# A change to a kernel

A Trainium2 kernel in raw Bass. Each change is traced through the code before it is run; then its result is given, and at the end why.

## The inputs

From the reference program:

~~~python
D_MODEL = 1024
BATCH = 1
SEQ = 256
DEPTH = 1
HEAD_DIM = 64
SCALE = HEAD_DIM ** -0.5
NSA_HEADS = 8
NSA_GROUPS = 2
NSA_HPG = NSA_HEADS // NSA_GROUPS
CMP_LEN = 32
CMP_STRIDE = 16
CMP_HIDDEN = 128
SEL_BLOCK = 64
SEL_TOPN = 8
WINDOW = 256
WIN_QBLOCK = 128
MOBA_HEADS = 4
MOBA_BLOCK = 256
MOBA_TOPK = 3
MEM_LEN = 256
MEM_HEADS = 4
GATHER_QCHUNK = 32
N_BRANCHES = 3
D_FF = -(-8 * D_MODEL // (3 * 256)) * 256
REL_BUCKETS = 32
REL_MAX_DIST = 128
N_BIAS_HEADS = NSA_HEADS + MOBA_HEADS
RMS_EPS = 1e-6
NEG_INF = -1e30
FORCE_SCORE = 1e4
NSA_Q_W = NSA_HEADS * HEAD_DIM
NSA_KV_W = NSA_GROUPS * HEAD_DIM
NSA_GATE_W = NSA_HEADS * 3
MOBA_W = MOBA_HEADS * HEAD_DIM
MEM_W = MEM_HEADS * HEAD_DIM
SPLIT_SIZES = (NSA_Q_W,) + (NSA_KV_W,) * 6 + (NSA_GATE_W,) + (MOBA_W,) * 3 + (MEM_W,) + (D_MODEL,) * N_BRANCHES
IN_WIDTH = sum(SPLIT_SIZES)
kernel_name = 'hybrid_nsa_moba_memory_block'
_drawn_inputs = setup_inputs
def setup_inputs(seed: int = 0) -> dict:
    key = jax.random.key(seed)
    ks = jax.random.split(key, 24)
    def nrm(k, shape, scale):
        return jax.random.normal(k, shape, jnp.float32) * scale
    def gain(k):
        return 1.0 + 0.05 * jax.random.normal(k, (DEPTH, D_MODEL), jnp.float32)
    return {
        'x': nrm(ks[0], (BATCH, SEQ, D_MODEL), 1.0),
        'mem': nrm(ks[1], (BATCH, MEM_LEN, D_MODEL), 1.0),
        'rel_bias': nrm(ks[2], (REL_BUCKETS, N_BIAS_HEADS), 0.1),
        'pre_mix_g': gain(ks[3]),
        'mem_norm_g': gain(ks[4]),
        'post_mix_g': gain(ks[5]),
        'w_in': nrm(ks[6], (DEPTH, D_MODEL, IN_WIDTH), D_MODEL ** -0.5),
        'cmp_pos_k': nrm(ks[7], (DEPTH, CMP_LEN, HEAD_DIM), 0.02),
        'cmp_w1_k': nrm(ks[8], (DEPTH, CMP_LEN * HEAD_DIM, CMP_HIDDEN), (CMP_LEN * HEAD_DIM) ** -0.5),
        'cmp_w2_k': nrm(ks[9], (DEPTH, CMP_HIDDEN, HEAD_DIM), CMP_HIDDEN ** -0.5),
        'cmp_pos_v': nrm(ks[10], (DEPTH, CMP_LEN, HEAD_DIM), 0.02),
        'cmp_w1_v': nrm(ks[11], (DEPTH, CMP_LEN * HEAD_DIM, CMP_HIDDEN), (CMP_LEN * HEAD_DIM) ** -0.5),
        'cmp_w2_v': nrm(ks[12], (DEPTH, CMP_HIDDEN, HEAD_DIM), CMP_HIDDEN ** -0.5),
        'w_mem_kv': nrm(ks[13], (DEPTH, D_MODEL, 2 * MEM_W), D_MODEL ** -0.5),
        'w_nsa_o': nrm(ks[14], (DEPTH, NSA_Q_W, D_MODEL), NSA_Q_W ** -0.5),
        'w_moba_o': nrm(ks[15], (DEPTH, MOBA_W, D_MODEL), MOBA_W ** -0.5),
        'w_mem_o': nrm(ks[16], (DEPTH, MEM_W, D_MODEL), MEM_W ** -0.5),
        'w_mix_out': nrm(ks[17], (DEPTH, D_MODEL, D_MODEL), D_MODEL ** -0.5),
        'pre_ffn_g': gain(ks[18]),
        'post_ffn_g': gain(ks[19]),
        'w_ffn_gate': nrm(ks[20], (DEPTH, D_MODEL, D_FF), D_MODEL ** -0.5),
        'w_ffn_up': nrm(ks[21], (DEPTH, D_MODEL, D_FF), D_MODEL ** -0.5),
        'w_ffn_down': nrm(ks[22], (DEPTH, D_FF, D_MODEL), D_FF ** -0.5),
    }
def setup_inputs(seed=0):
    import zlib
    import numpy as np
    out = dict(_drawn_inputs(seed))
    spreads = {}
    factors = {'mem_norm_g': 2.885, 'cmp_pos_k': 64.0, 'cmp_pos_v': 14.984, 'rel_bias': 3.505}
    for name, (base, spread) in spreads.items():
        noise = np.random.default_rng([zlib.crc32(name.encode()), seed]).standard_normal(out[name].shape)
        drawn = base * np.exp(spread * noise) if base else spread * noise
        out[name] = __import__('jax').numpy.asarray(drawn.astype(out[name].dtype))
    for name, factor in factors.items():
        out[name] = (out[name] * factor).astype(out[name].dtype)
    return out
~~~

## The kernel

This version passes the check below. Parts that the changes do not touch are left out, as marked.

~~~python
from contextlib import ExitStack
import concourse.bass as bass
from concourse import mybir
F32 = mybir.dt.float32
F32R = mybir.dt.float32r
ALU = mybir.AluOpType
ACT = mybir.ActivationFunctionType
AX = mybir.AxisListType.X
P = 128
SEQ = 256
TILES = SEQ // P
D = 1024
KD = D // P
HD = 64
SCALE = HD ** -0.5
NSA_H, GROUPS, HPG = 8, 2, 4
# ... lines 17 to 19 left out
NCMP = (SEQ - CMP_LEN) // CMP_STRIDE + 1
# ... lines 21 to 23 left out
KF = D_FF // P
EPS = 1e-6
MASKED = -1e30
C_Q, C_KC, C_VC, C_KS, C_VS, C_KW, C_VW, C_GN = 0, 512, 640, 768, 896, 1024, 1152, 1280
C_QM, C_KM, C_VM, C_QX, C_GATES = 1304, 1560, 1816, 2072, 2328
ATT_W = C_GATES
# ... lines 30 to 36 stand in the diff
UNITS = U_DOWN + 2 * KF // 4
V_GATE, V_MOBA, V_MEM, V_GATE_NSA, V_NSA, V_MIX, V_GU, V_DOWN = 24, 40, 42, 44, 52, 56, 2 * U_GU, 2 * U_DOWN
FFN_PARTS = [[V_GU + 9, V_GU + 10, V_GU + 11, V_GU + 12], [V_GU + 13, V_GU + 14]]
# ... lines 40 to 42 left out
QK_BATCHES = [("compress", 0), ("q", Q_NSA), ("q", Q_NSA + 2), ("k", K_SEL), ("q", Q_MOBA), ("k", K_MOBA), ("k", K_MEM), ("q", Q_MEM)]
QK_COMPRESS, QK_LAST = 0, 7
G_W, MASK_W = 384, 127
G_ROOM = 64
# ... lines 47 to 63 left out
    return job + 1 if job < CMP_SLOT - 1 else job + 2
def ring(v):
    w = v - V_GU
# ... lines 67 to 74 stand in the diff
    memf = a["mem"][0].rearrange("(t p) d -> p t d", p=P)
    gxt, memt = a["gx"], a["memt"].rearrange("(k p) n -> p k n", p=P)
    outf = out[0].rearrange("(t p) d -> p t d", p=P)
# ... lines 78 to 82 left out
    with ExitStack() as ctx:
        def sb(name, shape, dt=F32, stack=ctx):
            return stack.enter_context(nc.sbuf_tensor(name, shape, dt))
        def psum(name, shape):
            return ctx.enter_context(nc.psum_tensor(name, shape, F32))
        def sem(name):
            return ctx.enter_context(nc.semaphore(name))
# ... lines 90 to 101 stand in the diff
        eps = sb("eps", [P, 1])
        ssq = sb("ssq", [P, 8, TILES])
        part = sb("part", [P, 2, 2, TILES])
        rstd = sb("rstd", [P, 8, TILES])
        small = sb("small", [P, 48])
        with ExitStack() as s:
            memh = sb("memh", [P, KD, SEQ], F32R, s)
            with ExitStack() as early:
                memt0 = sb("memt0", [P, KD, SEQ], F32, early)
            meml = sb("meml", [P, KD, SEQ], F32R, s)
# ... lines 112 to 117 left out
        late = ExitStack()
# ... lines 119 to 154 left out
        with late:
            ah = sb("ah", [P, KF, SEQ], F32R, late)
            al = sb("al", [P, KF, SEQ], F32R, late)
# ... lines 158 to 165 stand in the diff
        sbank = psum("sbank", [P, 2, 512])
        ptb = psum("ptb", [P, 512])
        ob = psum("ob", [P, 512])
        quad = [sbank[:, 0], sbank[:, 1], ptb[:], ob[:]]
        loaded = [sem(f"loaded{i}") for i in range(RAW)]
        hi_done = sem("hi_done")
        lo_done = sem("lo_done")
        mm_done = sem("mm_done")
        acc0_done = sem("acc0_done")
        ev = [sem("ev0"), sem("ev1")]
        xd, xsd, memd, memtd = sem("xd"), sem("xsd"), sem("memd"), sem("memtd")
        xtd = [sem(f"xtd{i}") for i in range(5)]
        constd = sem("constd")
        sub0d, sub2d = [sem(f"sub0d{i}") for i in range(2)], sem("sub2d")
        posd, biasd, cmpd, gpostd = sem("posd"), sem("biasd"), sem("cmpd"), sem("gpostd")
        grow_done, g_stored, tb_d = sem("grow_done"), sem("g_stored"), sem("tb_d")
        out_d = sem("out_d")
        zeroed = sem("zeroed")
        dve_c = sem("dve_c")
        ssq_done, root_done, rstd_done = sem("ssq_done"), sem("root_done"), sem("rstd_done")
        tp_done, th_done, tl_done = sem("tp_done"), sem("th_done"), sem("tl_done")
        eps_set, bias_row = sem("eps_set"), sem("bias_row")
        xh_done, xl_done, memh_done, meml_done = sem("xh_done"), sem("xl_done"), sem("memh_done"), sem("meml_done")
        tbc_done = sem("tbc_done")
        qk_pe, qk_ev = sem("qk_pe"), [sem("qk_ev0"), sem("qk_ev1")]
        cmp_pos, cmp_g, cmp_pe, cmp_dve, cmp_act = sem("cmp_pos"), sem("cmp_g"), sem("cmp_pe"), sem("cmp_dve"), sem("cmp_act")
        s_done, x_done, e_done, r_done, p_done = (sem("s_done"), sem("x_done"), sem("e_done"), sem("r_done"),
                                                  sem("p_done"))
        t_done, te_done, pv_done = sem("t_done"), sem("te_done"), sem("pv_done")
        oh_done, ol_done = sem("oh_done"), sem("ol_done")
# ... lines 196 to 204 stand in the diff
            return c - SLICE if c >= SLICE else 3 * SLICE + c
        def prob_cols(kind, t):
            if kind == "mem":
                return 256 * t, 256 * t + 256
            return (0, 128) if t == 0 else (128, 384)
        def turned_pairs(beta):
            kind, first = QK_BATCHES[beta]
            return (qt if kind == "q" else kt)[:, first:first + 2, :]
        def qk_bank(beta):
            bank = ob[:] if beta == QK_LAST else sbank[:, beta % 2]
            return bank.rearrange("p (a n) -> p a n", a=2)
        def compress_bank(kv):
            return (sbank[:, 0], ptb[:])[kv][:, 0:SEQ]
# ... lines 218 to 220 left out
        def half_rows(side):
            return slice(HD * side, HD * side + HD)
        def pair_queries(dst, src):
            return (dst.rearrange("p (i g d) -> p g i d", g=GROUPS, i=HPG),
# ... lines 225 to 249 stand in the diff
                else:
                    load.then_inc(loaded[1], 32)
            plain(2, w_in, 0, SLICE)
            plain(3, w_in, 4, SLICE)
            sp.dma_start(x0[:], xf).then_inc(xd, 16)
            def projection(b):
                w, c, width = (w_memkv, 0, SLICE) if b == B_MEMKV else \
                    (w_in, SLICE * min(b, B_MEMKV), ATT_TAIL if b == B_TAIL else SLICE)
                for half in range(2):
                    plain(2 * b + half, w, 4 * half, c, width)
            projection(2)
            sp.wait_ge(grow_done, 2)
            sp.dma_start(g_scratch, grow[:]).then_inc(g_stored, 16)
            sp.dma_start(memt0[:], memt).then_inc(memtd, 16)
            projection(3)
            sp.dma_start(mems[:], memf).then_inc(memd, 16)
# ... lines 266 to 282 left out
            for n in range(2):
                for half in range(2):
                    plain(u, w_mix, 4 * half, SLICE * n)
                    u += 1
            def gate_up(i, j):
                for half in range(2):
                    u, slot = U_GU + 2 * i + half, (2 * j + half) % RAW
# ... lines 290 to 299 stand in the diff
                for c in (0, 2):
                    n, k = divmod(4 * j + c, KF)
                    cut.append((raw[:, u % RAW, c:c + 2, :], w_down[:, k:k + 2, SLICE * n:SLICE * n + SLICE]))
                unit(u, u % RAW, cut)
            for t in range(TILES):
                for n in range(2):
                    c = slice(SLICE * n, SLICE * n + SLICE)
                    sp.wait_ge(fin_done[n], t + 1)
                    sp.dma_start(outf[:, t, c], xs[:, t, c]).then_inc(out_d, 16)
            sp.wait_ge(out_d, 16 * 4)
        @block.gpsimd
        def _(pool):
# ... lines 312 to 330 left out
            for t, seen in ((0, 7), (1, NCMP)):
                src = tb[:, 0:NSA_H, 96 + P * t:97 + P * t]
# ... lines 333 to 337 left out
            for n, (kind, *_r) in enumerate(jobs):
                pool.wait_ge(r_done, n + 1)
                for t in range(TILES):
                    lo, hi = prob_cols(kind, t)
                    ins = nc.gpsimd.tensor_scalar(sx[:, n % 2, lo:hi], sx[:, n % 2, lo:hi], jst[:, 4, n, t:t + 1], 1.0,
                                                  ALU.mult, ALU.mult)
# ... lines 344 to 346 left out
            nc.gpsimd.dma_start(gpost[:], bass.AP(a["post_mix_g"].tensor, 0, [[0, P], [1, D]])).then_inc(gpostd, 16)
            for t in range(TILES):
                pool.wait_ge(ev[t], B_MIX + 2)
# ... lines 350 to 365 stand in the diff
                elif k in (4, 5):
                    act.wait_ge(sub2d, 16)
                else:
                    act.wait_ge(loaded[k // 4], 32)
                nc.scalar.activation(wh[:, ring(k // 2), k % 2], raw[:, k // 4, k % 4], ACT.Copy).then_inc(hi_done, 1)
# ... lines 371 to 378 stand in the diff
                    act.wait_ge(acc0_done, b + 1)
                else:
                    act.wait_ge(mm_done, v_last + 1)
            def round_hi(r, j):
                act.wait_ge(tp_done, 4 * (r - 2) + j + 1)
                bank = quad[j]
                if r == 3:
                    t, k0 = j // 2, 4 * (j % 2)
                    for kk in range(4):
                        g = 2 * KD + k0 + kk
                        ins = nc.scalar.activation(xh[:, k0 + kk, P * t:P * t + P], bank[:, P * kk:P * kk + P], ACT.Copy,
                                                   scale=gcol[:, g:g + 1])
# ... lines 391 to 396 left out
            def x_hi(k):
                act.wait_ge(xtd[k if k < 2 else 1 + k // 2], 16)
                nc.scalar.activation(xh[:, k], xt0[:, k], ACT.Copy, scale=gcol[:, KD + k:KD + k + 1]).then_inc(xh_done, 1)
            def mem_hi(k):
                nc.scalar.activation(memh[:, k], memt0[:, k], ACT.Copy, scale=gcol[:, k:k + 1]).then_inc(memh_done, 1)
            def roots(i, t0=0, t1=TILES):
                nc.scalar.activation(small[:, 2 * i + t0:2 * i + t1], ssq[:, i, t0:t1], ACT.Sqrt, bias=eps[:],
                                     scale=1.0 / D).then_inc(root_done, 1)
# ... lines 405 to 407 left out
            split[0] = IN_PIECES
            def squares_of(i, src, t):
                nc.scalar.activation(src[:, t], src[:, t], ACT.Square, accum_out=ssq[:, i, t:t + 1]).then_inc(ssq_done, 1)
            hi_to(6)
            act.wait_ge(xd, 16)
            act.wait_ge(eps_set, 1)
            squares_of(1, x0, 0)
            act.wait_ge(ssq_done, 2)
# ... lines 416 to 422 stand in the diff
                    dst, i, w = kvm[:, 0, :], 0, SLICE
                else:
                    w, c = width(v_last), pat_col(SLICE * min(b, B_MEMKV))
                    dst, i = pat[:, 0, c:c + w], 1
                src = acc[:, b % 2, 0, 0:w]
                if b == B_ATT:
                    dst, src = pair_queries(dst, src)
                nc.scalar.activation(dst, src, ACT.Copy, scale=rstd[:, i, 0:1]).then_inc(ev[0], 1)
            def evac_qk(beta):
                act.wait_ge(qk_pe, beta + 1)
                nc.scalar.activation(turned_pairs(beta), qk_bank(beta), ACT.Copy).then_inc(qk_ev[beta % 2], 1)
            evac_cols(0)
            def compress_input(kv):
                bank = compress_bank(kv)
                for g in range(GROUPS):
                    for jj in range(2):
                        src = bank[HD * g:HD * g + HD, jj:jj + 1]
# ... lines 440 to 472 left out
            nc.scalar.activation(gsig[:], pat[:, :, pat_col(C_GN):pat_col(C_GN) + 3 * NSA_H], ACT.Tanh,
                    scale=0.5).then_inc(cmp_act, 1)
# ... lines 475 to 481 left out
            nc.scalar.activation(xc[:, :, :, 0:NCMP], xc[:, :, :, 0:NCMP], ACT.Exp, scale=SCALE).then_inc(cmp_act, 1)
            def evac_gate(b, v_last):
                for t in range(TILES):
                    act.wait_ge(ev[t], b)
                    wait_block(b, t, v_last)
                    c = D + SLICE * (b - B_GATE) if b < B_MOBA else SLICE * (b - B_GATE_NSA)
                    nc.scalar.activation(gates[:, t, c:c + SLICE], acc[:, b % 2, t], ACT.Tanh,
                                         scale=rstd[:, 4, t:t + 1]).then_inc(ev[t], 1)
            def evac_pt(n):
# ... lines 491 to 493 left out
                nc.scalar.activation(turned[n % 6], ptb[:].rearrange("p (t q) -> p t q", t=2), ACT.Copy).then_inc(te_done, 1)
            def evac_o(n):
                if ends_group(n):
                    p, count = group_output(n)
                    act.wait_ge(pv_done, n // 4 + 1)
# ... lines 499 to 505 stand in the diff
                if n < JOBS:
                    kind = jobs[n][0]
                    act.wait_ge(x_done, n + 1)
                    src = sbank if kind == "mem" else sx
                    if n >= 2:
                        act.wait_ge(t_done, t_count(n - 2))
                    for t in range(TILES):
                        lo, hic = prob_cols(kind, t)
                        ins = nc.scalar.activation(sx[:, n % 2, lo:hic], src[:, n % 2, lo:hic], ACT.Exp,
                                                   bias=jst[:, 1, n, t:t + 1], scale=SCALE,
# ... lines 516 to 525 left out
                if n == 23:
                    evac_gate(B_GATE_NSA, V_GATE + n)
            hi_to(V_NSA - 1 + AHEAD)
            evac_gate(B_GATE_NSA + 1, V_NSA - 1)
            hi_to(V_NSA + 2 + AHEAD)
            for j in range(2):
                round_hi(2, j)
            hi_to(V_MIX + AHEAD)
            for j in range(2, 4):
                round_hi(2, j)
            nc.scalar.preload_act_table(ACT.Sqrt)
            def squares(i, n, t, b, v_last):
# ... lines 538 to 544 stand in the diff
                squares(0, 0, t, B_MIX, V_MIX + 3)
            hi_to(V_GU + 1)
            squares(0, 1, 0, B_MIX + 1, V_MIX + 7)
            act.wait_ge(sum_done, 1)
            roots(2, 0, 1)
            hi_to(V_GU + 3)
            round_hi(3, 0)
            hi_to(V_GU + 4)
# ... lines 553 to 556 left out
            hi_to(V_GU + 5)
            for j in (2, 3):
                round_hi(3, j)
            hi_to(V_GU + AHEAD + 3)
            for n in range(2):
                act.wait_ge(x1_done[n], 2)
            for t in range(TILES):
                nc.scalar.activation(yb[:, t], xs[:, t], ACT.Square, accum_out=ssq[:, 3, t:t + 1]).then_inc(ssq_done, 1)
            act.wait_ge(ssq_done, 6)
# ... lines 566 to 604 stand in the diff
                hi_to(v_last + FFN_AHEAD)
                for t in range(TILES):
                    squares(1, n, t, B_DOWN + n, v_last)
                    if n:
                        act.wait_ge(sum_done, 3 + t)
                        roots(4, t, t + 1)
# ... lines 611 to 620 stand in the diff
                                        ALU.subtract).then_inc(lo_done, 1)
# ... lines 622 to 628 stand in the diff
                chain[0] += 1
                ins.then_inc(dve_c, 1)
                dve.wait_ge(dve_c, chain[0])
            def wait_block(b, t, v_last):
                if t == 0:
                    dve.wait_ge(acc0_done, b + 1)
                else:
                    dve.wait_ge(mm_done, v_last + 1)
            def round_lo(r, j):
                dve.wait_ge(th_done, 4 * (r - 2) + j + 1)
                bank = quad[j]
                if r == 3:
                    t, k0 = j // 2, 4 * (j % 2)
# ... lines 642 to 669 left out
            nc.vector.tensor_scalar(grow[:, MASK_W:MASK_W + SEQ], ob[0:BIAS_H, 0:SEQ], 1.0 / SCALE, None,
                                    ALU.mult).then_inc(grow_done, 1)
            nc.vector.memset(grow[:, 0:MASK_W], MASKED / SCALE)
            nc.vector.memset(grow[:, MASK_W + SEQ:G_W], 0.0).then_inc(grow_done, 1)
            def squares_of(i, src, t):
                nc.vector.tensor_tensor_reduce(out=src[:, t], in0=src[:, t], in1=src[:, t], scale=1.0, scalar=0.0, op0=ALU.mult,
                                               op1=ALU.add, accum_out=ssq[:, i, t:t + 1]).then_inc(ssq_done, 1)
            lo_to(6)
# ... lines 678 to 680 left out
            reciprocals(1, 1)
            dve.wait_ge(rstd_done, 1)
# ... lines 683 to 689 stand in the diff
                else:
                    w, c = width(v_last), pat_col(SLICE * min(b, B_MEMKV))
                    dst, i = pat[:, 1, c:c + w], 1
                src = acc[:, b % 2, 1, 0:w]
                if b == B_ATT:
                    dst, src = pair_queries(dst, src)
                nc.vector.tensor_scalar(dst, src, rstd[:, i, 1:2], None, ALU.mult).then_inc(ev[1], 1)
            def compress_input_v():
                bank = compress_bank(1)
                dve.wait_ge(qk_pe, QK_COMPRESS + 1)
                for g in range(GROUPS):
                    for jj in range(2):
                        src = bank[HD * g:HD * g + HD, jj:jj + 1]
# ... lines 703 to 771 left out
            def merge(b):
                c = SLICE * (b % 2)
                branch = {B_MOBA: 1, B_MEM: 2, B_NSA: 0}[b - b % 2]
                v_last = {B_MOBA: V_MOBA, B_MEM: V_MEM}[b - b % 2] + b % 2 if b < B_NSA else V_NSA + 2 * (b - B_NSA) + 1
# ... lines 776 to 792 left out
            for n in range(JOBS + 2):
# ... lines 794 to 839 left out
                if n >= 2 and ends_group(n - 2):
                    p, count = group_output(n - 2)
                    dve.wait_ge(oh_done, (n - 2) // 4 + 1)
                    nc.vector.tensor_tensor(ol[:, p:p + count, :], ob[:, 0:256 * count].rearrange("p (a n) -> p a n", a=count),
                                            oh[:, p:p + count, :].bitcast(F32), ALU.subtract).then_inc(ol_done, 1)
            merge(B_NSA)
            lo_to(V_NSA + 2 + AHEAD)
# ... lines 847 to 849 left out
            lo_to(V_MIX + AHEAD)
            for j in range(2, 4):
# ... lines 852 to 859 stand in the diff
                                        ALU.add).then_inc(sum_done, 1)
            def norm(t, root_count, slot, c):
                dve.wait_ge(root_done, root_count)
                nc.vector.reciprocal(rstd[:, slot, t:t + 1], small[:, c + t:c + t + 1]).then_inc(rstd_done, 1)
                dve.wait_ge(rstd_done, root_count)
            def add_residual(i, t, n, slot, signal):
                cols = slice(SLICE * n, SLICE * n + SLICE)
                dve.wait_ge(ev[t], B_MIX + 1 + 2 * i + n)
                nc.vector.scalar_tensor_tensor(xs[:, t, cols], yb[:, t, cols], rstd[:, slot, t:t + 1], xs[:, t, cols],
                                               ALU.mult, ALU.add).then_inc(signal[n], 1)
# ... lines 870 to 882 left out
            lo_to(V_GU + 4)
# ... lines 884 to 887 left out
            lo_to(V_GU + 5)
# ... lines 889 to 892 left out
            lo_to(V_GU + AHEAD + 3)
            dve.wait_ge(root_done, 5)
# ... lines 895 to 929 stand in the diff
                gain(1, 0, t, B_DOWN)
            lo_to(V_DOWN + 21)
# ... lines 932 to 937 left out
        @block.tensor
        def _(pe):
            def product(bank, h, l, k, t, slot, s, w, first, last):
                c = slice(P * t, P * t + P)
# ... lines 942 to 944 left out
            def sub(v, slot, parity, h, l, k0, w, first, last):
                pe.wait_ge(lo_done, v + 1 + IN_PIECES)
                for t in range(TILES):
                    for s in range(2):
                        ins = product(acc[:, parity, t], h, l, k0 + s, t, slot, s, w,
                                      first and s == 0, last and s == 1)
                    if t == 0 and last:
                        ins.then_inc(acc0_done, 1)
                ins.then_inc(mm_done, 1)
            def free_acc(b):
                if b < 2:
                    return
                for t in range(TILES):
                    pe.wait_ge(ev[t], b - 1)
# ... lines 959 to 966 left out
            def first_block(after):
                for k in range(PIECES):
                    slot, s = ring(k // 2), k % 2
# ... lines 970 to 1001 left out
            def transpose_bank(r, j, src):
                bank = quad[j]
                if r == 3:
                    t, k0 = j // 2, 4 * (j % 2)
# ... lines 1006 to 1019 left out
            def qk_batch(beta, blocks_ready, sources):
# ... lines 1021 to 1030 left out
                for i, src in enumerate(sources):
                    dst = compress_bank(i) if beta == QK_COMPRESS else qk_bank(beta)[:, i]
# ... lines 1033 to 1200 left out
            def first_ffn_block():
# ... lines 1202 to 1209 left out
                def low(t, i):
# ... lines 1211 to 1214 left out
                    if t == 1:
                        ins.then_inc(mm_done, 1)
                    elif i == 3:
                        ins.then_inc(acc0_done, 1)
# ... lines 1219 to 1227 left out
                for half in range(2):
                    for i in (2 * half, 2 * half + 1):
                        high(1, i)
                    if half == 0:
# ... lines 1232 to 1256 stand in the diff
            ffn_body(2, 0, False)
            with nc.tensor.Fori(0, (GU_BLOCKS - 3) // 2) as it:
# ... lines 1259 to 1272 stand in the diff
    dist = np.arange(SEQ)
    exact = BUCKETS // 2
    safe = np.maximum(dist, 1).astype(np.float32)
# ... lines 1276 to 1308 left out
~~~

## The check

Each version is built for the chip and then run in the instruction-level simulator with its race detector on. The run must end, and the outputs must be finite and agree with the reference within bounds. A version can fail by a data race, a semaphore race, a deadlock, NaN or inf, wrong values, a read of memory that it has not written, or a refusal by the build. The simulator fills memory that was never written with NaN and refuses most reads of bytes that still belong to an earlier tile. The race detector takes semaphore waits and drains, with what follows from them, as order. Queue order serves between TensorE's matmuls and transposes, except in the row-tile case below; on another engine it does not order a compute instruction's write after an earlier compute instruction's read, whatever the distance. It also counts as data races, when nothing orders them, two engines on one PSUM bank and 32-partition quadrant, reads included; two matmuls from different row tiles of one tiling mode into one bank and quadrant; and two Pool instructions in which different Q7 cores both read or both write the same 16 partitions, the cores being counted from each operand's start partition. A wait on an engine's compute instruction covers its earlier compute instructions. Most reads of SBUF or PSUM bytes last written under another tensor's name are refused, padding included.

## Change 1, to the kernel above

~~~diff
--- before.py
+++ after.py
@@ -30,7 +30,7 @@
 SLICE = 512
 ATT_TAIL = ATT_W - 4 * SLICE
 RAW, SUBS, FFN_SUBS, IN_PIECES = 4, 6, 4, 4
-AHEAD, FFN_AHEAD = SUBS - 1, FFN_SUBS - 1
+FRONT_AHEAD, AHEAD, FFN_AHEAD = 3, SUBS - 1, FFN_SUBS - 1
 B_ATT, B_MEMKV, B_TAIL, B_GATE, B_MOBA, B_MEM, B_GATE_NSA, B_NSA, B_MIX, B_GU, B_DOWN = 0, 4, 5, 6, 10, 12, 14, 16, 18, 20, 31
 GU_BLOCKS, GU_W = 11, 256
 U_GU, U_DOWN = 32, 54
@@ -67,8 +67,19 @@
     return w % SUBS if w < 2 * SUBS else w % FFN_SUBS
 def last_user(v):
     return v - SUBS if v - V_GU < 2 * SUBS + FFN_SUBS else v - FFN_SUBS
+def unit_of(v):
+    w = v - V_GU
+    if 4 <= w < 4 * GU_BLOCKS:
+        return U_GU + w // 4 * 2 + w % 2, w % 4 // 2
+    return v // 2, v % 2
+def is_features(v):
+    return 4 <= v - V_GU < 4 * GU_BLOCKS
+def holds_features(u):
+    return not isinstance(u, int) or U_GU + 2 <= u < U_DOWN
 def look_ahead(n):
-    return AHEAD - 1 if n < 6 else AHEAD
+    return min(AHEAD, max(FRONT_AHEAD - 1, n - 1))
+def hi_look_ahead(n):
+    return min(AHEAD, max(FRONT_AHEAD, n))
 def build_layer(nc, a, out, g_scratch):
     jobs = job_plan()
     xf = a["x"][0].rearrange("(t p) d -> p t d", p=P)
@@ -90,12 +101,12 @@
         raw = sb("raw", [P, RAW, 4, SLICE])
         wh = sb("wh", [P, SUBS, 2, SLICE], F32R)
         wl = sb("wl", [P, SUBS, 2, SLICE], F32R)
-        xh = sb("xh", [P, KD, SEQ], F32R)
         with ExitStack() as early:
-            gx = sb("gx", [P, G_ROOM + KD * SEQ], F32, early)
+            gx = sb("gx", [P, G_ROOM + KD * 2 * SEQ], F32, early)
         sb("gains", [P, G_ROOM])
-        xl = sb("xl", [P, KD, SEQ], F32R)
-        gcol, xt0 = gx[:, 0:3 * KD], gx[:, G_ROOM:].rearrange("p (k n) -> p k n", k=KD)
+        xlh = sb("xlh", [P, KD, 2, SEQ], F32R)
+        xl, xh = xlh[:, :, 0, :], xlh[:, :, 1, :]
+        gcol, xt0 = gx[:, 0:3 * KD], gx[:, G_ROOM:].rearrange("p (k h n) -> p k h n", k=KD, h=2)[:, :, 0, :]
         const0 = sb("const0", [P, P + TILES + GROUPS * NCMP])
         add_groups = const0[:, P + TILES:]
         ident, row_any = const0[:, 0:P], const0[:, P:P + TILES]
@@ -158,8 +169,9 @@
             yb = sb("yb", [P, TILES, D], F32, late)
             with ExitStack() as early:
                 tmp = sb("tmp", [P, TILES, SLICE], F32, early)
-            silu = sb("silu", [P, TILES, GU_W], F32, late)
-            act_tok = sb("act_tok", [P, TILES, GU_W], F32, late)
+            glu = sb("glu", [P, TILES, 2, GU_W], F32, late)
+            silu, act_tok = glu[:, :, 0, :], glu[:, :, 1, :]
+            rowr = sb("rowr", [P, SEQ], F32, late)
             xs = sb("xs", [P, TILES, D], F32, late)
             gpost = sb("gpost", [P, D], F32, late)
         acc = psum("acc", [P, 2, TILES, 512])
@@ -196,9 +208,19 @@
         silu_done, prod_done, at_done, ah_done, al_done = (sem("silu_done"), sem("prod_done"), sem("at_done"),
                                                            sem("ah_done"), sem("al_done"))
         y_done, m_done = sem("y_done"), sem("m_done")
+        rowr_pe, rowr_done, gate_done = sem("rowr_pe"), sem("rowr_done"), sem("gate_done")
+        copy_done, halves_done = sem("copy_done"), sem("halves_done")
         x1_done, fin_done = [sem("x1_done0"), sem("x1_done1")], [sem("fin_done0"), sem("fin_done1")]
         sq_done, sum_done, scaled = sem("sq_done"), sem("sum_done"), sem("scaled")
         block = ctx.enter_context(nc.Block())
+        def x_columns(k0, k1):
+            return gxt[:, G_ROOM + SEQ * k0:G_ROOM + SEQ * k1].rearrange("p (k n) -> p k n", n=SEQ)
+        def raw_part(slot, part, features):
+            if features:
+                return raw[:, slot].rearrange("p k (g c n) -> p k g c n", g=2, c=2)[:, :, :, part, :]
+            return raw[:, slot, 2 * part:2 * part + 2, :]
+        def part_of(tile, slot):
+            return tile[:, slot].rearrange("p a (b g n) -> p (a b) g n", b=2, g=2)
         def width(v):
             return ATT_TAIL if v // 4 == B_TAIL else SLICE
         def pat_col(c):
@@ -225,25 +247,24 @@
                     src.rearrange("p (g i d) -> p g i d", g=GROUPS, i=HPG))
         @block.sync
         def _(sp):
-            def free_slot(u):
+            def free_slot(u, half):
                 if isinstance(u, int) and u < RAW:
                     return
                 d = u - RAW
-                sp.wait_ge(lo_done, 4 * d + 4 if isinstance(d, int) and d < 2 else 2 * d + 6)
+                freed_at = 4 * d + 4 if isinstance(d, int) and d < 2 else 2 * d + (7 if holds_features(d) and half == 0 else 6)
+                sp.wait_ge(lo_done, freed_at)
             def unit(u, slot, parts):
-                free_slot(u)
+                free_slot(u, slot % 2)
                 for dst, src in parts:
                     sp.dma_start(dst, src).then_inc(loaded[slot], 32 // len(parts))
             def plain(u, src, k0, c0, w=SLICE):
                 unit(u, u % RAW, [(raw[:, u % RAW, :, 0:w], src[:, k0:k0 + 4, c0:c0 + w])])
-            def x_columns(k0, k1):
-                return slice(G_ROOM + SEQ * k0, G_ROOM + SEQ * k1)
             for s in range(2):
                 sp.dma_start(raw[:, 0, s], w_in[:, s, 0:SLICE]).then_inc(sub0d[s], 16)
             sp.dma_start(raw[:, 0, 2:4], w_in[:, 2:4, 0:SLICE]).then_inc(loaded[0], 32)
             for half in range(2):
                 k = 4 + 2 * half
-                sp.dma_start(gx[:, x_columns(k, k + 2)], gxt[:, x_columns(k, k + 2)]).then_inc(xtd[3 + half], 16)
+                sp.dma_start(xt0[:, k:k + 2], x_columns(k, k + 2)).then_inc(xtd[3 + half], 16)
                 load = sp.dma_start(raw[:, 1, 2 * half:2 * half + 2], w_in[:, k:k + 2, 0:SLICE])
                 if half == 0:
                     load.then_inc(sub2d, 16)
@@ -290,10 +311,11 @@
                     unit(u, slot, [(raw[:, slot, :, GU_W * c:GU_W * c + GU_W],
                                     w[:, 4 * half:4 * half + 4, bass.ds(i * GU_W, GU_W)])
                                    for c, w in enumerate((w_gate, w_up))])
-            gate_up(0, 0)
-            with nc.sync.Fori(0, (GU_BLOCKS - 1) // 2) as it:
+            for i in range(3):
+                gate_up(i, i % 2)
+            with nc.sync.Fori(0, (GU_BLOCKS - 3) // 2) as it:
                 for j in range(2):
-                    gate_up(it * 2 + (1 + j), 1 - j)
+                    gate_up(it * 2 + (3 + j), 1 - j)
             for j in range(2 * KF // 4):
                 u = U_DOWN + j
                 cut = []
@@ -350,16 +372,18 @@
             nc.gpsimd.dma_start(gpost[:], bass.AP(a["post_ffn_g"].tensor, 0, [[0, P], [1, D]])).then_inc(gpostd, 16)
         @block.scalar
         def _(act):
-            for i, (k0, k1) in enumerate(((0, 1), (1, 2), (2, 4))):
-                cols = slice(G_ROOM + SEQ * k0 if k0 else 0, G_ROOM + SEQ * k1)
-                nc.scalar.dma_start(gx[:, cols], gxt[:, cols]).then_inc(xtd[i], 16)
+            nc.scalar.dma_start(gx[:, 0:G_ROOM + SEQ], gxt[:, 0:G_ROOM + SEQ]).then_inc(xtd[0], 16)
+            for i, (k0, k1) in ((1, (1, 2)), (2, (2, 4))):
+                nc.scalar.dma_start(xt0[:, k0:k1], x_columns(k0, k1)).then_inc(xtd[i], 16)
             nc.scalar.preload_act_table(ACT.Sqrt)
             split = [0]
-            def hi(v, k, slot, half, w, first_load, user):
+            def hi(v, k, slot, part, w, first_load, user, features):
                 act.wait_ge(loaded[slot], first_load)
                 if not (isinstance(user, int) and user < 0):
                     act.wait_ge(mm_done, user + 1)
-                nc.scalar.activation(wh[:, k, :, 0:w], raw[:, slot, 2 * half:2 * half + 2, 0:w], ACT.Copy).then_inc(hi_done, 1)
+                src = raw_part(slot, part, features)
+                dst = part_of(wh, k) if features else wh[:, k, :, 0:w]
+                nc.scalar.activation(dst, src if features else src[:, :, 0:w], ACT.Copy).then_inc(hi_done, 1)
             def first_hi(k):
                 if k < 2:
                     act.wait_ge(sub0d[k], 16)
@@ -371,8 +395,8 @@
             def hi_to(v_end):
                 while split[0] <= min(v_end, 2 * UNITS - 1):
                     v = split[0]
-                    u = v // 2
-                    hi(v, ring(v), u % RAW, v % 2, width(v), 32 * (u // RAW + 1), last_user(v))
+                    u = unit_of(v)[0]
+                    hi(v, ring(v), u % RAW, unit_of(v)[1], width(v), 32 * (u // RAW + 1), last_user(v), is_features(v))
                     split[0] += 1
             def wait_block(b, t, v_last):
                 if t == 0:
@@ -416,7 +440,7 @@
             roots(1)
             def evac_cols(b):
                 v_last = 4 * b + 3
-                hi_to(v_last + AHEAD)
+                hi_to(v_last + FRONT_AHEAD)
                 act.wait_ge(rstd_done, 2 if b >= B_MEMKV else 1)
                 wait_block(b, 0, v_last)
                 if b == B_MEMKV:
@@ -499,7 +523,7 @@
                     nc.scalar.activation(oh[:, p:p + count, :], ob[:, 0:256 * count].rearrange("p (a n) -> p a n", a=count),
                                          ACT.Copy).then_inc(oh_done, 1)
             for n in range(JOBS + 2):
-                hi_to(V_GATE + n + AHEAD)
+                hi_to(V_GATE + n + hi_look_ahead(n))
                 if n == CMP_SLOT:
                     act.wait_ge(t_done, CMP_SLOT)
                     nc.scalar.activation(pct[:], ptb[:], ACT.Copy).then_inc(te_done, 1)
@@ -538,7 +562,7 @@
                 wait_block(b, t, v_last)
                 if n:
                     act.wait_ge(sq_done, 4 * i + 2)
-                nc.scalar.activation(tmp[:, t], acc[:, b % 2, t], ACT.Square,
+                nc.scalar.activation(tmp[:, t], acc[:, b % 2, t], ACT.Square, scale=rstd[:, 3, t:t + 1] if i else 1.0,
                         accum_out=part[:, i, n, t:t + 1]).then_inc(sq_done, 1)
             hi_to(V_MIX + 3 + AHEAD)
             for t in range(TILES):
@@ -566,39 +590,64 @@
             roots(3)
             nc.scalar.preload_act_table(ACT.Silu)
             def ffn_hi(i, j, s):
+                block, w = divmod(FFN_AHEAD + s, 4)
+                parity = (j + block) % 2
                 v = V_GU + FFN_AHEAD + s + 4 * i
-                vj = FFN_AHEAD + s + 4 * j
-                hi(v, vj % FFN_SUBS, (vj // 2) % RAW, vj % 2, SLICE, ((V_GU + vj) // 2 // RAW + 1) * 32 + (i - j) * 16, v - FFN_SUBS)
-            def ffn_ah(i):
-                act.wait_ge(at_done, i + 1)
-                nc.scalar.activation(ah[:, bass.ds(i * 2, 2), :], ptb[:], ACT.Copy).then_inc(ah_done, 1)
-            def ffn_act(i, j, first, parts=None):
+                hi(v, w % FFN_SUBS, 2 * parity + w % 2, w // 2, SLICE, (U_GU // RAW + 1) * 32 + (i + (block - parity)) * 16, v - FFN_SUBS, True)
+            def silu_tokens():
+                for t in range(TILES):
+                    if t == 0:
+                        act.wait_ge(acc0_done, B_GU + 1)
+                    else:
+                        act.wait_ge(mm_done, V_GU + 4)
+                    nc.scalar.activation(silu[:, t], acc[:, B_GU % 2, t, 0:GU_W], ACT.Silu,
+                                         scale=rstd[:, 3, t:t + 1]).then_inc(silu_done, 1)
+            def ah_turned():
+                act.wait_ge(at_done, 1)
+                nc.scalar.activation(ah[:, 0:2, :], ptb[:], ACT.Copy).then_inc(ah_done, 1)
+            def second_halves(i, c):
+                act.wait_ge(mm_done, i * 4 + (V_GU + 2 * c + 2))
+                if not isinstance(i, int) or i > 1:
+                    act.wait_ge(al_done, 2 * i + (c - 2))
+                nc.scalar.activation(glu[:, c], acc[:, 1 - c, :, SEQ:2 * SEQ], ACT.Copy).then_inc(copy_done, 1)
+            def silu_features(i, c):
+                act.wait_ge(gate_done, 2 * i + (c - 1))
+                nc.scalar.activation(silu[:, c], silu[:, c], ACT.Silu).then_inc(silu_done, 1)
+            def ah_features(i, c):
+                act.wait_ge(prod_done, 2 * i + (c + 1))
+                nc.scalar.activation(ah[:, bass.ds(i * 2 + c, 1), :], act_tok[:, c:c + 1], ACT.Copy).then_inc(ah_done, 1)
+            def ffn_act(i, j, parts=None):
                 for s in range(4):
+                    block, c = (i - 1, 1) if s < 2 else (i, 0)
+                    if s % 2 == 0:
+                        second_halves(block, c)
                     if parts is None:
                         ffn_hi(i, j, s)
                     elif s < len(parts):
                         hi_to(parts[s])
-                    if s == 2 and not first:
-                        ffn_ah(i - 1)
-                for t in range(TILES):
-                    if t == 0:
-                        act.wait_ge(acc0_done, i + (B_GU + 1))
-                    else:
-                        act.wait_ge(mm_done, i * 4 + (V_GU + 4))
-                    if not first:
-                        act.wait_ge(prod_done, i * 2 + (t - 1))
-                    nc.scalar.activation(silu[:, t], acc[:, j % 2, t, 0:GU_W], ACT.Silu,
-                            scale=rstd[:, 3, t:t + 1]).then_inc(silu_done, 1)
+                    (silu_features, ah_features)[s % 2](block, c)
             act.wait_ge(rstd_done, 5)
-            ffn_act(0, 0, True, ())
-            ffn_act(1, 1, False, FFN_PARTS[0])
-            ffn_act(2, 0, False, FFN_PARTS[1])
+            silu_tokens()
+            hi_to(FFN_PARTS[0][1])
+            act.wait_ge(rowr_pe, 1)
+            nc.scalar.activation(rowr[:], sbank[:, 0, 0:SEQ], ACT.Copy).then_inc(rowr_done, 1)
+            ah_turned()
+            second_halves(1, 0)
+            hi_to(FFN_PARTS[0][2])
+            silu_features(1, 0)
+            hi_to(FFN_PARTS[0][3])
+            ah_features(1, 0)
+            ffn_act(2, 0, FFN_PARTS[1])
             with nc.scalar.Fori(0, (GU_BLOCKS - 3) // 2) as it:
                 for j in range(2):
-                    ffn_act(it * 2 + (3 + j), 1 - j, False)
+                    ffn_act(it * 2 + (3 + j), 1 - j)
             split[0] = V_GU + 4 * GU_BLOCKS + FFN_AHEAD
+            second_halves(GU_BLOCKS - 1, 1)
+            hi_to(V_DOWN + FFN_AHEAD)
+            silu_features(GU_BLOCKS - 1, 1)
+            hi_to(V_DOWN + 1 + FFN_AHEAD)
+            ah_features(GU_BLOCKS - 1, 1)
             hi_to(V_DOWN + 2 + FFN_AHEAD)
-            ffn_ah(GU_BLOCKS - 1)
             nc.scalar.preload_act_table(ACT.Sqrt)
             for n in range(2):
                 v_last = V_DOWN + 11 * n + 10
@@ -611,10 +660,14 @@
         @block.vector
         def _(dve):
             split = [0]
-            def lo(v, k, slot, half, w):
+            def lo(v, k, slot, part, w, features):
                 dve.wait_ge(hi_done, v + 1 + IN_PIECES)
-                nc.vector.tensor_tensor(wl[:, k, :, 0:w], raw[:, slot, 2 * half:2 * half + 2, 0:w],
-                                        wh[:, k, :, 0:w].bitcast(F32), ALU.subtract).then_inc(lo_done, 1)
+                src = raw_part(slot, part, features)
+                if features:
+                    nc.vector.tensor_tensor(part_of(wl, k), src, part_of(wh, k).bitcast(F32), ALU.subtract).then_inc(lo_done, 1)
+                else:
+                    nc.vector.tensor_tensor(wl[:, k, :, 0:w], src[:, :, 0:w], wh[:, k, :, 0:w].bitcast(F32),
+                                            ALU.subtract).then_inc(lo_done, 1)
             def first_lo(k):
                 dve.wait_ge(hi_done, k + 1)
                 nc.vector.tensor_tensor(wl[:, ring(k // 2), k % 2], raw[:, k // 4, k % 4], wh[:, ring(k // 2), k % 2].bitcast(F32),
@@ -622,7 +675,7 @@
             def lo_to(v_end):
                 while split[0] <= min(v_end, 2 * UNITS - 1):
                     v = split[0]
-                    lo(v, ring(v), v // 2 % RAW, v % 2, width(v))
+                    lo(v, ring(v), unit_of(v)[0] % RAW, unit_of(v)[1], width(v), is_features(v))
                     split[0] += 1
             chain = [0]
             def link(ins):
@@ -683,7 +736,7 @@
             link(nc.vector.tensor_scalar(rstd[:, 4, :], rstd[:, 1, :], 0.5, None, ALU.mult))
             def evac_cols(b):
                 v_last = 4 * b + 3
-                lo_to(v_last + AHEAD)
+                lo_to(v_last + FRONT_AHEAD)
                 wait_block(b, 1, v_last)
                 if b == B_MEMKV:
                     dst, i, w = kvm[:, 1, :], 0, SLICE
@@ -852,8 +905,11 @@
                 round_lo(2, j)
             def gain(i, n, t, b0):
                 dve.wait_ge(sq_done, 4 * i + 2 * n + t + 1)
-                nc.vector.tensor_tensor(yb[:, t, SLICE * n:SLICE * n + SLICE], acc[:, (b0 + n) % 2, t],
-                                        gpost[:, SLICE * n:SLICE * n + SLICE], ALU.mult).then_inc(ev[t], 1)
+                y, bank, g = yb[:, t, SLICE * n:SLICE * n + SLICE], acc[:, (b0 + n) % 2, t], gpost[:, SLICE * n:SLICE * n + SLICE]
+                if i:
+                    nc.vector.scalar_tensor_tensor(y, bank, rstd[:, 3, t:t + 1], g, ALU.mult, ALU.mult).then_inc(ev[t], 1)
+                else:
+                    nc.vector.tensor_tensor(y, bank, g, ALU.mult).then_inc(ev[t], 1)
             def sum_halves(i, t):
                 dve.wait_ge(sq_done, 4 * i + 2 + t + 1)
                 nc.vector.tensor_tensor(ssq[:, 2 * i + 2, t:t + 1], part[:, i, 0, t:t + 1], part[:, i, 1, t:t + 1],
@@ -895,35 +951,58 @@
             reciprocals(3, 3)
             dve.wait_ge(rstd_done, 5)
             def ffn_lo(i, j, s):
-                vj = FFN_AHEAD + s + 4 * j
-                lo(V_GU + FFN_AHEAD + s + 4 * i, vj % FFN_SUBS, (vj // 2) % RAW, vj % 2, SLICE)
-            def ffn_al(i):
-                dve.wait_ge(ah_done, i + 1)
-                nc.vector.tensor_tensor(al[:, bass.ds(i * 2, 2), :], ptb[:].rearrange("p (k n) -> p k n", k=2),
-                                        ah[:, bass.ds(i * 2, 2), :].bitcast(F32), ALU.subtract).then_inc(al_done, 1)
-            def ffn_dve(i, j, first, parts=None):
+                block, w = divmod(FFN_AHEAD + s, 4)
+                lo(V_GU + FFN_AHEAD + s + 4 * i, w % FFN_SUBS, 2 * ((j + block) % 2) + w % 2, w // 2, SLICE, True)
+            def products_tokens():
+                for t in range(TILES):
+                    dve.wait_ge(silu_done, t + 1)
+                    nc.vector.tensor_tensor(act_tok[:, t], acc[:, B_GU % 2, t, GU_W:2 * GU_W], silu[:, t],
+                                            ALU.mult).then_inc(prod_done, 1)
+            def al_turned():
+                dve.wait_ge(ah_done, 1)
+                nc.vector.tensor_tensor(al[:, 0:2, :], ptb[:].rearrange("p (k n) -> p k n", k=2),
+                                        ah[:, 0:2, :].bitcast(F32), ALU.subtract).then_inc(al_done, 1)
+            def sums_features(i, c):
+                dve.wait_ge(copy_done, 2 * i + (c - 1))
+                nc.vector.tensor_tensor(glu[:, c], acc[:, 1 - c, :, 0:SEQ], glu[:, c], ALU.add).then_inc(halves_done, 1)
+                dve.wait_ge(halves_done, 2 * i + (c - 1))
+                nc.vector.tensor_tensor(silu[:, c], silu[:, c], rowr[:], ALU.mult).then_inc(gate_done, 1)
+            def products_features(i, c):
+                dve.wait_ge(silu_done, 2 * i + (c + 1))
+                nc.vector.tensor_tensor(act_tok[:, c], act_tok[:, c], silu[:, c], ALU.mult).then_inc(prod_done, 1)
+            def al_features(i, c):
+                dve.wait_ge(ah_done, 2 * i + c)
+                nc.vector.tensor_tensor(al[:, bass.ds(i * 2 + c, 1), :], act_tok[:, c:c + 1], ah[:, bass.ds(i * 2 + c, 1), :].bitcast(F32),
+                                        ALU.subtract).then_inc(al_done, 1)
+            def ffn_dve(i, j, parts=None):
                 for s in range(4):
+                    block, c = (i - 1, 1) if s < 2 else (i, 0)
+                    if s % 2 == 0:
+                        sums_features(block, c)
                     if parts is None:
                         ffn_lo(i, j, s)
                     elif s < len(parts):
                         lo_to(parts[s])
-                    if s == 2 and not first:
-                        ffn_al(i - 1)
-                for t in range(TILES):
-                    dve.wait_ge(silu_done, i * 2 + (t + 1))
-                    if not first:
-                        dve.wait_ge(at_done, i)
-                    nc.vector.scalar_tensor_tensor(act_tok[:, t], acc[:, j % 2, t, GU_W:2 * GU_W], rstd[:, 3, t:t + 1],
-                                                   silu[:, t], ALU.mult, ALU.mult).then_inc(prod_done, 1)
-            ffn_dve(0, 0, True, ())
-            ffn_dve(1, 1, False, FFN_PARTS[0])
-            ffn_dve(2, 0, False, FFN_PARTS[1])
+                    (products_features, al_features)[s % 2](block, c)
+            products_tokens()
+            lo_to(V_GU + 4 + FFN_AHEAD + 1)
+            al_turned()
+            dve.wait_ge(rowr_done, 1)
+            sums_features(1, 0)
+            lo_to(FFN_PARTS[0][2])
+            products_features(1, 0)
+            lo_to(FFN_PARTS[0][3])
+            al_features(1, 0)
+            ffn_dve(2, 0, FFN_PARTS[1])
             with nc.vector.Fori(0, (GU_BLOCKS - 3) // 2) as it:
                 for j in range(2):
-                    ffn_dve(it * 2 + (3 + j), 1 - j, False)
+                    ffn_dve(it * 2 + (3 + j), 1 - j)
             split[0] = V_GU + 4 * GU_BLOCKS + FFN_AHEAD
-            lo_to(V_DOWN + 2 + FFN_AHEAD)
-            ffn_al(GU_BLOCKS - 1)
+            sums_features(GU_BLOCKS - 1, 1)
+            lo_to(V_DOWN + FFN_AHEAD)
+            products_features(GU_BLOCKS - 1, 1)
+            lo_to(V_DOWN + 1 + FFN_AHEAD)
+            al_features(GU_BLOCKS - 1, 1)
             dve.wait_ge(gpostd, 32)
             lo_to(V_DOWN + 10 + FFN_AHEAD)
             for t in range(TILES):
@@ -1232,25 +1311,40 @@
                         new_x_bank(1, 1)
                     for i in (2 * half, 2 * half + 1):
                         low(1, i)
+            def features_sub(v, slot, c, half):
+                pe.wait_ge(lo_done, v + 1 + IN_PIECES)
+                h, l = part_of(wh, slot), part_of(wl, slot)
+                for gu in range(2):
+                    for kk in range(4):
+                        k = 4 * half + kk
+                        nc.tensor.matmul(acc[:, 1 - c, gu], h[:, kk, gu], xlh[:, k].rearrange("p h n -> p (h n)"),
+                                         start=(k == 0), stop=False)
+                        ins = nc.tensor.matmul(acc[:, 1 - c, gu, SEQ:2 * SEQ], l[:, kk, gu], xh[:, k], start=False, stop=(k == KD - 1))
+                ins.then_inc(mm_done, 1)
             def ffn_body(i, j, first):
-                if first:
-                    free_acc(B_GU + 1)
-                else:
-                    pe.wait_ge(prod_done, i * 2 - 2)
                 for s in range(4):
+                    if first and s == 0:
+                        free_acc(B_GU + 1)
+                    elif first and s == 2:
+                        pe.wait_ge(prod_done, 2)
+                    elif s % 2 == 0:
+                        pe.wait_ge(halves_done, 2 * i + (s // 2 - 3))
                     slot = ring(4 * i + V_GU + s) if isinstance(i, int) else s
-                    sub(i * 4 + (V_GU + s), slot, j, xh, xl, 2 * s, SLICE, s == 0, s == 3)
-                    if s == 1:
-                        ffn_turn_at(i)
-            def ffn_turn_at(i):
-                pe.wait_ge(prod_done, i * 2)
-                if not isinstance(i, int) or i > 1:
-                    pe.wait_ge(al_done, i - 1)
-                for kk in range(2):
-                    for t in range(TILES):
-                        ins = nc.tensor.transpose(ptb[:, 256 * kk + P * t:256 * kk + P * t + P],
-                                                  act_tok[:, t, P * kk:P * kk + P], ident)
-                ins.then_inc(at_done, 1)
+                    features_sub(i * 4 + (V_GU + s), slot, s // 2, s % 2)
+                    if first and s == 0:
+                        pe.wait_ge(rstd_done, 5)
+                        for t in range(TILES):
+                            r = rstd[:, 3, t:t + 1]
+                            ins = nc.tensor.transpose(sbank[:, 0, P * t:P * t + P],
+                                                      bass.AP(r.tensor, r.offset, [r.ap[0], [0, P]]), ident)
+                        ins.then_inc(rowr_pe, 1)
+                    if first and s == 1:
+                        pe.wait_ge(prod_done, 2)
+                        for kk in range(2):
+                            for t in range(TILES):
+                                ins = nc.tensor.transpose(ptb[:, 256 * kk + P * t:256 * kk + P * t + P],
+                                                          act_tok[:, t, P * kk:P * kk + P], ident)
+                        ins.then_inc(at_done, 1)
             free_acc(B_GU)
             first_ffn_block()
             ffn_body(1, 1, True)
@@ -1259,14 +1353,14 @@
                 for j in range(2):
                     ffn_body(it * 2 + (3 + j), 1 - j, False)
             for n in range(2):
-                pe.wait_ge(prod_done, 2 * (GU_BLOCKS - 1 + n))
+                pe.wait_ge(halves_done, 2 * (GU_BLOCKS - 1) - 1 + n)
+                if n == 0:
+                    pe.wait_ge(al_done, 2 * (GU_BLOCKS - 1) - 1)
                 for i in range(11 if n == 0 else 8):
                     v = V_DOWN + 11 * n + i
+                    if n == 0 and i == 10:
+                        pe.wait_ge(al_done, 2 * (GU_BLOCKS - 1) + 1)
                     sub(v, ring(v), (B_DOWN + n) % 2, ah, al, 2 * i, SLICE, i == 0, i == 10)
-                    if n == 0 and i == 1:
-                        ffn_turn_at(GU_BLOCKS)
-                    if n == 0 and i == 8:
-                        pe.wait_ge(al_done, GU_BLOCKS)
             by_tiles(B_DOWN + 1, V_DOWN + 19, 3, ah, al, 16, first=False)
 def bucket_onehot():
     import numpy as np
~~~

### Trace

1. Hunks in order.
 - Constants: `FRONT_AHEAD` = 3 is added; the line with `B_GU, B_DOWN = ... 20, 31` stays as context.
 - Helpers: `unit_of`, `is_features`, `holds_features`; both look-aheads reshaped.
 - `xlh` [P,8,2,256] replaces `xh` and `xl`; `gx` and `xt0` follow its stride.
 - `glu` holds `silu` and `act_tok`; `rowr` is new; five semaphores are new.
 - SP: `free_slot` takes a half, three peeled `gate_up` blocks, x loads via `x_columns`.
 - ACT: `hi` by part, `evac_cols` look-ahead, `squares` scale, FFN stages rewritten.
 - DVE: `lo`, `gain` and FFN stages rewritten.
 - PE: `features_sub` replaces `sub` for gate/up blocks 1..10; row transpose added; down-projection waits changed.

2. Layout of the x tiles. `xt0[:, k]` sits at offset 64+512k in `gx`, the bytes of `xl[:, k]` once the 64-word `gains` room is skipped. The `xh` half is never written under the name `gx`. The DMA destinations are [P,n,256] and match `x_columns`. ACT's first load, `gx[:, 0:G_ROOM + SEQ]`, covers the gains plus k=0. Consistent.

3. Weight layout. `raw_part` takes [P,4,2,128] for one 128-feature part c. `part_of` merges strides 512 and 256 into a kk axis of 4, giving the same shape. The stationary operand is [128,128]. The moving operand `xlh[:, k]` has 512 columns, one bank of output. Columns 0:256 gather h·xl, 256:512 gather h·xh + l·xh. Their sum is the wanted product. `start=(k == 0)` clears the bank once per part and `gu`, each in its own bank, and the later 256-column product follows it. The maths holds.

4. Raw slots. Are units overwritten early? In block i, unit 0 is read by w=0 and w=2, so it is free at `lo_done` = 64+4i+3+4 = 2d+7. Unit 1 is free after w=3, at 64+4i+8 = 2d+6 with d=33+2i. `freed_at` gives exactly these. The load threshold for block B is 288+16(B−parity): B=3 gives 320, and unit 38 needs 32·(9+1)=320. It agrees.

5. Split ring. `ffn_hi` at i=3, s=0: v=79, w=3, waits `mm_done` 76, which covers sub 73, the previous user of slot 3. At s=1: v=80, slot 0, user 76. PE uses slot s for symbolic i. For the peeled part, v=74 is ring 4, user 68, wait 69; PE block 1 s=0 supplies that from low parts already made up to 72. No cycle there. With `FRONT_AHEAD`, evacuation of block b splits up to 4b+6, beyond the needed 4b+3, and the job look-ahead only falls to 2 and 3 at the start.

6. Feature pipeline counts. `second_halves(i,c)` waits `mm_done` 4i+64+2c+2: for (1,0) that is 70, after v=69. `copy_done`, `halves_done` and `gate_done` are 1 for (1,0), and the formula 2i+c−1 gives 1. `silu_done` and `prod_done` start at 2 from the tokens, so (1,0) is 3 = 2i+c+1. `ah_done` and `al_done` start at 1, so (1,0) is 2 = 2i+c. For (10,1): halves 20, al 21. All match.

7. Overwrites. Can `second_halves` overwrite `act_tok` while DVE reads it? For i>1 it waits `al_done` 2i+c−2, the count of (i−1,c). For i=1, `ah_turned` first waits `at_done`, whose transposes follow `prod_done` 2. PE reuses the banks `acc[:, 1 - c]` after `halves_done` 2i−3 or 2i−2, the same part of the previous block, and that DVE sum itself waits for the ACT copy. Closed on both sides, PSUM bank sharing included. `rowr`: a zero-step read of `rstd` transposed into `sbank[:, 0]`, then `rowr_pe`, `rowr_done`, and DVE waits. The earlier readers of that bank lie partly in left-out lines.

8. Scaling. The token product drops `rstd` on the up branch; the feature gate is scaled by `rowr`, the up branch is not. The missing factor comes back in `squares` with `scale=rstd[:, 3, ...]` and in `gain` through `scalar_tensor_tensor`, with one PSUM input only. Consistent.

9. Removed increments. The old `ffn_body` called `sub`, which does `if t == 0 and last: ins.then_inc(acc0_done, 1)` once per block. `features_sub` ends in `ins.then_inc(mm_done, 1)` only, and nothing else in the new `ffn_body` raises `acc0_done`. Who still waits on it? `silu_tokens` waits for B_GU+1 = 21: blocks 0..19 give 20 and `first_ffn_block` gives 21. That passes.

10. Next waiter: `squares(1, n, t, B_DOWN + n, v_last)` calls `wait_block(b, t, v_last)`, and for t=0 this is `act.wait_ge(acc0_done, b + 1)` with b=31, so 32. Blocks 21..30 now contribute nothing. After block 20 the count is 21; the down block n=0 raises it once at i=10, to 22. For n=1 the printed `sub` calls run i=0..7 with `last` false, leaving `by_tiles`, whose body is left out and unchanged. Could it supply ten? Before the change, block 31's own increment was the 32nd and block 32's wait was for 33, so the scheme was one per block. The ceiling is about 23.

11. Consequence. ACT stops in `squares(1, 0, 0, 31, 118)`. `sq_done` does not advance, so DVE stops in `gain(1, 0, ...)`, `fin_done` is not raised, and SP waits for its output store. The other counters there, `mm_done` 119 and `al_done` 21, are reachable. No other engine increments `acc0_done` in printed code.

12. Weighing. The layouts, ring slots, overwrites and new semaphores close. The missing ten increments are met on every schedule, at the start of the down projection's evacuation. The forecast is a hang, with a small remainder for an earlier fault in the space or in left-out lines.

Verdict before the run: it deadlocks (chance of passing: 3 in 100).

### Result

The version failed with a data race.

~~~text
RaceCondition: Single-core race (core 0)
WRITE(raw) without proper synchronization with prior op READ(raw) which is Activation instruction #342, but this WRITE is only synchronized with Activation instructions through #340. The current op is SDMA packets on HWDGE queue of SP (qSPDynamicHW) engines 0,1,2,3,4,5,6,7,8,9,10,11,12,13,14,15 (#96 on engine 0).
Prior Instruction I-1112 : ACT Activation wait:S[mm_done]>=R[Activation_tmp_1109] out=[dt.float32r@wh_set+2048:[[6144, 128], [1, 1024]]] in=[dt.float32@raw_set+4224:[[8192, 128], [256, 8], [1, 128]], 0, 1, 0] func=ActivationFunctionType.Copy  update:S[hi_done]++1
Current Instruction I-226 :  SP DMACopy wait:S[lo_done]>=114 out=[dt.float32@raw_set+4096:[[8192, 128], [512, 2], [1, 512]]] in=[dt.float32@in_w_ffn_down_set+2097152:[[1024, 128], [131072, 2], [1, 512]]] queue=qSPDynamicHW mode=Copy oob_is_err=True cce_op=AluOpType.bypass single_packet=False ant_dge_precooked=True  update:S[loaded2]+=16
~~~

## Trying a fix

The write is unit 58 (`w_ffn_down`, k=16, slot 2): 2·54+6=114, so v=109 is split. The unsynchronised read is ACT's feature part 1 of slot 2. In the last loop pass, i=10 and j=0, `ffn_hi` splits v=107..110, but 108..110 belong to down units 54 and 55. The new `ffn_hi` reads them as features: slot 2 part 0, slot 3 part 0, slot 2 part 1. So v=110 reads slot 2 after count 114, and `sub` would get wrong weights. `ffn_lo` slips alike. A repair must split 107 as features and 108..110 plainly: blocks 9 and 10 are peeled onto `hi_to` and `lo_to`, which choose the layout by v. Separately, step 9's ten missing `acc0_done` increments leave step 10's wait for 32 unmet; one per feature block restores every count.

~~~diff
--- before.py
+++ after.py
@@ -639,8 +639,10 @@
             ah_features(1, 0)
             ffn_act(2, 0, FFN_PARTS[1])
-            with nc.scalar.Fori(0, (GU_BLOCKS - 3) // 2) as it:
+            with nc.scalar.Fori(0, (GU_BLOCKS - 5) // 2) as it:
                 for j in range(2):
                     ffn_act(it * 2 + (3 + j), 1 - j)
-            split[0] = V_GU + 4 * GU_BLOCKS + FFN_AHEAD
+            split[0] = V_GU + 4 * (GU_BLOCKS - 2) + FFN_AHEAD
+            for i in (GU_BLOCKS - 2, GU_BLOCKS - 1):
+                ffn_act(i, i % 2, range(V_GU + 4 * i + FFN_AHEAD, V_GU + 4 * i + FFN_AHEAD + 4))
             second_halves(GU_BLOCKS - 1, 1)
             hi_to(V_DOWN + FFN_AHEAD)
@@ -995,8 +997,10 @@
             al_features(1, 0)
             ffn_dve(2, 0, FFN_PARTS[1])
-            with nc.vector.Fori(0, (GU_BLOCKS - 3) // 2) as it:
+            with nc.vector.Fori(0, (GU_BLOCKS - 5) // 2) as it:
                 for j in range(2):
                     ffn_dve(it * 2 + (3 + j), 1 - j)
-            split[0] = V_GU + 4 * GU_BLOCKS + FFN_AHEAD
+            split[0] = V_GU + 4 * (GU_BLOCKS - 2) + FFN_AHEAD
+            for i in (GU_BLOCKS - 2, GU_BLOCKS - 1):
+                ffn_dve(i, i % 2, range(V_GU + 4 * i + FFN_AHEAD, V_GU + 4 * i + FFN_AHEAD + 4))
             sums_features(GU_BLOCKS - 1, 1)
             lo_to(V_DOWN + FFN_AHEAD)
@@ -1321,4 +1325,6 @@
                                          start=(k == 0), stop=False)
                         ins = nc.tensor.matmul(acc[:, 1 - c, gu, SEQ:2 * SEQ], l[:, kk, gu], xh[:, k], start=False, stop=(k == KD - 1))
+                    if gu == 0 and c == 1 and half == 1:
+                        ins.then_inc(acc0_done, 1)
                 ins.then_inc(mm_done, 1)
             def ffn_body(i, j, first):
~~~

The loops now cover blocks 3..8, the peeled calls 9 and 10. Splits run 103..110 and leave `split[0]` at 111, as the next lines expect. Unit 54 is read only by v=108 and 109, so count 114 covers both. `acc0_done` reaches 31 after block 10 and 32 at the first down block. The count 33 rests on the left-out `by_tiles`. Remaining risks are a hidden fault in the output stage or in values; a pass is more likely. Chance of passing: 80 in 100.

The patched version passed the check.

The pass bears out the two repairs together: the race is gone, the run ends and the values agree. It does not test the `acc0_done` hunk alone, so the hang was never seen. The forecast's count of 33 rested on the left-out `by_tiles`, and the finished run agrees with it. The patched version was not run on a chip. The patch cures both faults and keeps the look-ahead. It unrolls two more blocks on ACT and DVE, so that v=108 to 110 are split by their own layout, and adds one `acc0_done` increment per feature block on PE.

## Why change 1 failed

The rule that decides the case is in the code: the count that releases a slot must cover the slot's last read, and each split must use the slot and layout of its own unit. Before the change, `(vj // 2) % RAW` and `vj % 2` were right for gate/up and down units alike, so the look-ahead could run past block 10. With v=110 and j=0 it gave slot 3, half 0, which is unit 55's.

The second fault has its own rule: a wait for a count needs increments that add up to that count. One per block from `sub` used to supply them.

A chip would be harmed by the first fault too. Besides the unordered overwrite, v=108 to 110 are split from wrong places, so the down weights are wrong. A count that is never reached would hang it. Neither was run on a chip.

The trace in hindsight. Step 5 stopped short: its sums hold, but they cover only i=3 and a peeled value, although `ffn_hi` runs three parts ahead. Step 4's counts hold for the gate/up readers, but it looked at no reader beyond those blocks, so it missed the stray read of slot 2. Step 12's "The layouts, ring slots, overwrites and new semaphores close" is therefore false, and so is its forecast that the run ends in a hang. It was assumed that every part split in the loop belongs to a gate/up block. Comparing i=10's values of `v = V_GU + FFN_AHEAD + s + 4 * i` with `return 4 <= v - V_GU < 4 * GU_BLOCKS` would have shown that the loop's `True` is wrong for three parts.

Steps 9 to 11 point to a real second fault by the code's count; the hang itself was not run. The patched version removes it with `if gu == 0 and c == 1 and half == 1`, giving 21+10+1 = 32. The trace ranked it as met first, but unit 58's DMA is released at `lo_done` 114, before down block n=0 is evacuated.

To carry over. When a look-ahead loop gets a new data layout, evaluate its last trip plus the look-ahead, and check that every index still belongs to the phase whose layout and slot formula it uses.
